# A change to a kernel

A Trainium2 kernel in raw Bass. Each change is traced through the code before it is run; then its result is given, and at the end why.

## The inputs

From the reference program:

~~~python
D_MODEL = 1024
BATCH = 1
SEQ = 1024
DEPTH = 1
DEC_BATCH = 8
DEC_SEQ = 16
PAST_LEN = 1024
CHUNK = 64
ML_HEADS = 4
ML_DH = D_MODEL // ML_HEADS
ML_W = ML_HEADS * ML_DH
CONV_CH = D_MODEL
CONV_W = 31
CONV_BUF = CONV_W - 1
XA_HEADS = 4
XA_DH = D_MODEL // XA_HEADS
XA_W = XA_HEADS * XA_DH
MEM_LEN = 256
N_BRANCH = 3
BRANCH_W = 1024
D_FF = -(-8 * D_MODEL // (3 * 256)) * 256
IN_SIZES = (ML_W, ML_W, ML_W, ML_W, ML_HEADS, ML_HEADS, 2 * CONV_CH, XA_W, N_BRANCH * D_MODEL)
N_IN = sum(IN_SIZES)
IN_SPLITS = tuple(int(s) for s in np.cumsum(IN_SIZES)[:-1])
RMS_EPS = 1e-6
LN_EPS = 1e-5
kernel_name = "hybrid_mlstm_conformer_memxattn_stream_step"
_drawn_inputs = setup_inputs
def setup_inputs(seed: int = 0) -> dict:
    key = jax.random.key(seed)
    ks = jax.random.split(key, 32)
    nrm = lambda k, shape, s: jax.random.normal(k, shape, jnp.float32) * s
    gain = lambda k, shape: 1.0 + 0.05 * jax.random.normal(k, shape, jnp.float32)
    f_bias = jnp.linspace(3.0, 6.0, ML_HEADS, dtype=jnp.float32)[None, :] + nrm(ks[0], (DEPTH, ML_HEADS), 0.1)
    i_bias = nrm(ks[1], (DEPTH, ML_HEADS), 0.1)
    return {
        "x_prompt": nrm(ks[2], (BATCH, SEQ, D_MODEL), 1.0),
        "x_sample": nrm(ks[3], (DEC_BATCH, DEC_SEQ, D_MODEL), 1.0),
        "mem_prompt": nrm(ks[4], (BATCH, MEM_LEN, D_MODEL), 1.0),
        "state_mlstm_c": nrm(ks[5], (DEPTH, DEC_BATCH, ML_HEADS, ML_DH, ML_DH), ML_DH ** -0.5),
        "state_mlstm_n": nrm(ks[6], (DEPTH, DEC_BATCH, ML_HEADS, ML_DH), 0.1),
        "state_mlstm_m": nrm(ks[7], (DEPTH, DEC_BATCH, ML_HEADS), 0.5),
        "state_conv": nrm(ks[8], (DEPTH, DEC_BATCH, CONV_BUF, CONV_CH), 0.5),
        "cache_mem_k": nrm(ks[9], (DEPTH, DEC_BATCH, MEM_LEN, XA_HEADS, XA_DH), 1.0),
        "cache_mem_v": nrm(ks[10], (DEPTH, DEC_BATCH, MEM_LEN, XA_HEADS, XA_DH), 1.0),
        "norm_mix_pre": gain(ks[11], (DEPTH, D_MODEL)),
        "norm_mix_post": gain(ks[12], (DEPTH, D_MODEL)),
        "norm_ffn_pre": gain(ks[13], (DEPTH, D_MODEL)),
        "norm_ffn_post": gain(ks[14], (DEPTH, D_MODEL)),
        "w_in": nrm(ks[15], (DEPTH, D_MODEL, N_IN), D_MODEL ** -0.5),
        "b_gate": jnp.concatenate([i_bias, f_bias], axis=-1),
        "mlstm_head_norm": gain(ks[16], (DEPTH, ML_W)),
        "conv_w": nrm(ks[17], (DEPTH, CONV_W, CONV_CH), CONV_W ** -0.5),
        "conv_b": nrm(ks[18], (DEPTH, CONV_CH), 0.02),
        "conv_ln_g": gain(ks[19], (DEPTH, CONV_CH)),
        "conv_ln_b": nrm(ks[20], (DEPTH, CONV_CH), 0.02),
        "mem_norm": gain(ks[21], (DEPTH, D_MODEL)),
        "w_mem_kv": nrm(ks[22], (DEPTH, D_MODEL, 2 * XA_W), D_MODEL ** -0.5),
        "w_branch": nrm(ks[23], (DEPTH, N_BRANCH, BRANCH_W, D_MODEL), BRANCH_W ** -0.5),
        "w_out": nrm(ks[24], (DEPTH, D_MODEL, D_MODEL), D_MODEL ** -0.5),
        "w_ffn_in": nrm(ks[25], (DEPTH, D_MODEL, 2 * D_FF), D_MODEL ** -0.5),
        "w_ffn_out": nrm(ks[26], (DEPTH, D_FF, D_MODEL), D_FF ** -0.5),
    }
def setup_inputs(seed=0):
    import zlib
    import numpy as np
    out = dict(_drawn_inputs(seed))
    spreads = {}
    factors = {'conv_ln_b': 4.655}
    for name, (base, spread) in spreads.items():
        noise = np.random.default_rng([zlib.crc32(name.encode()), seed]).standard_normal(out[name].shape)
        drawn = base * np.exp(spread * noise) if base else spread * noise
        out[name] = __import__('jax').numpy.asarray(drawn.astype(out[name].dtype))
    for name, factor in factors.items():
        out[name] = (out[name] * factor).astype(out[name].dtype)
    return out
~~~

## The kernel

This version passes the check below. Parts that the changes do not touch are left out, as marked.

~~~python
from contextlib import ExitStack
import concourse.bass as bass
from concourse import mybir
F32 = mybir.dt.float32
F32R = mybir.dt.float32r
ACT = mybir.ActivationFunctionType
ALU = mybir.AluOpType
AX_X = mybir.AxisListType.X
P = 128
D = 1024
KT = D // P
SEQ = 1024
NB, TS = 8, 16
NTOK = SEQ + NB * TS
NT = NTOK // P
NPT = SEQ // P
TC = NTOK // 3
H, DH = 4, 256
MEM = 256
CW = 31
CB = CW - 1
DFF = 2816
FT = DFF // P
FK = FT // 2
# ... lines 25 to 27 left out
RAW, SPLIT = 4, 2
GA, GB, QQ, KK, VV, OO, XQ, GT = 0, 8, 16, 24, 32, 40, 48, 56
NPROJ = 80
# ... lines 31 to 37 left out
CONV, MLSTM, XATT = 1, 0, 2
class Steps:
    def __init__(self, eng, sem):
        self.eng, self.sem, self.base, self.n = eng, sem, 0, 0
    def mark(self, ins):
        ins.then_inc(self.sem, 1)
        self.n += 1
    def wait(self, back=0):
        self.eng.wait_ge(self.sem, self.base + self.n - back)
# ... lines 47 to 56 left out
def hybrid_step(nc, a, o):
    ctx = ExitStack()
    with ctx:
        def sb(name, shape, dt=F32, scope=ctx):
            return scope.enter_context(nc.sbuf_tensor(name, shape, dt))
        def sem(name):
            return ctx.enter_context(nc.semaphore(name))
        A_hi, A_lo = sb("A_hi", [P, KT, NTOK], F32R), sb("A_lo", [P, KT, NTOK], F32R)
# ... lines 65 to 87 left out
        x_in = sb("x_in", [P, 2, D], F32, s_norm)
        sq = sb("sq", [P, D], F32, s_norm)
        x_s = sb("x_s", [P, 2, D], F32, s_norm)
# ... lines 91 to 93 left out
        x_T = sb("x_T", [P, 2, 4, P], F32, s_norm)
        vec_in = sb("vec_in", [7 * KT, P], F32, s_norm)
        tap_in = sb("tap_in", [124, 2, P], F32, s_norm)
        hist_in = stage[0:4 * CB, :, 0:D]
        mem_hi, mem_lo = sb("mem_hi", [P, KT, MEM], F32R, s_norm), sb("mem_lo", [P, KT, MEM], F32R, s_norm)
        s_norm.close()
        s_memkv = ExitStack()
        kv_T = sb("kv_T", [P, 2, MEM], F32, s_memkv)
# ... lines 102 to 119 left out
        EXT = CB + SEQ + NB * (CB + TS)
        ext = sb("ext", [P, 2, EXT], F32, s_conv)
        c_out = sb("c_out", [P, 2, NTOK], F32, s_conv)
        s_conv.close()
# ... lines 124 to 131 stand in the diff
        decay = sb("decay", [P, H, P], F32, s_ml)
# ... lines 133 to 138 stand in the diff
        Cb_T = sb("Cb_T", [P, 2, 2, E1], F32, s_ml)
        v_own = sb("v_own", [P, 2, DH], F32, s_ml)
        n_in = y_T[0:NB * H, 0, 0:2].rearrange("p k c -> p (k c)")
        n_T = sb("n_T", [P, 2, NB * H], F32, s_ml)
        n_cols = sb("n_cols", [P, KT], F32, s_ml)
        n_row = o_in[0:KT, 0]
        keep8 = sb("keep8", [NB, H], F32, s_ml)
        s_ml.close()
# ... lines 147 to 149 left out
        x2 = sb("x2", [P, 3, D], F32, s_ff)
        nat = sb("nat", [P, 3, D], F32, s_ff)
        post = sb("post", [P, 2, D], F32, s_ff)
        ff_tmp = sb("ff_tmp", [P, 4, TC], F32, s_ff)
        n_ss, n_v, n_r = (sb(n, [P, 9], F32, s_ff) for n in ("n_ss", "n_v", "n_r"))
        oT, th = ff_tmp[:, 0:2], ff_tmp[:, 2:4]
        n_junk = ff_tmp[:].rearrange("p a n -> p (a n)")[:, 0:D]
# ... lines 157 to 170 stand in the diff
        part_out = sb("part_out", [P, 2, NTOK], F32, s_br)
        s_ln = ExitStack()
        cT = sb("cT", [P, KT, NTOK], F32, s_ln)
        ln_x = sb("ln_x", [P, KT, TC], F32, s_ln)
        ln_r = sb("ln_r", [P, TC], F32, s_ln)
        s_ln.close()
        prev_in = sb("prev_in", [P, 2, NTOK], F32, s_br)
        s_br.close()
        proj_d = nc.dram_tensor("proj_d", (NPROJ, P, NTOK), F32, kind="Internal").ap()
        conv_d = nc.dram_tensor("conv_d", (KT, P, NTOK), F32, kind="Internal").ap()
        kvT_d = nc.dram_tensor("kvT_d", (2 * KT, P, MEM), F32, kind="Internal").ap()
# ... lines 182 to 184 left out
        def early_sem(name):
            early.append(early_sems.enter_context(nc.semaphore(name)))
            return early[-1]
        def clear_early(eng):
            eng.sem_clear(range(min(x.num for x in early), max(x.num for x in early) + 1))
        w_loaded = [sem(f"w_loaded{s}") for s in range(RAW)]
        w_hi_done, w_lo_done, w_used = sem("w_hi_done"), sem("w_lo_done"), sem("w_used")
        phase_done = sem("phase_done")
        act_steps, dve_steps, pool_steps = sem("act_steps"), sem("dve_steps"), sem("pool_steps")
# ... lines 194 to 196 left out
        w_br_v = a["w_branch"][0].rearrange("b (k p) c -> b p k c", p=P)
        w_out_v = a["w_out"][0].rearrange("(k p) c -> p k c", p=P)
        w_fi_v = a["w_ffn_in"][0].rearrange("(k p) c -> p k c", p=P)
        w_fo_v = a["w_ffn_out"][0].rearrange("(z k p) c -> z p k c", p=P, k=FK)
        def load_w(sp, u, s, src, kt=KT):
# ... lines 202 to 209 left out
        def split_lo(pool, u, s, kt=KT):
            pool.wait_ge(w_hi_done, u + 1)
            nc.gpsimd.tensor_tensor(w_lo[:, s % SPLIT, 0:kt], w_raw[:, s, 0:kt],
                                    w_hi[:, s % SPLIT, 0:kt].bitcast(F32), ALU.subtract).then_inc(w_lo_done, 1)
# ... lines 214 to 222 left out
            product(outs, w_hi[:, s % SPLIT], w_lo[:, s % SPLIT], mh, ml, kt, start, stop).then_inc(w_used, 1)
        def end_phase(eng, n):
            eng.drain().then_inc(phase_done, 1)
            eng.wait_ge(phase_done, 5 * n)
# ... lines 227 to 236 stand in the diff
        m_src = a["mem_prompt"][0].rearrange("(t p) d -> t p d", p=P)
        def sp_norm(sp):
            for s in range(RAW):
                load_w(sp, s, s, w_kv_v[:, :, s * P:(s + 1) * P])
# ... lines 241 to 248 left out
            sp.wait_ge(wif_zero, 1)
            for g in range(2):
                sp.dma_start(wif[:, :, 32 * g:32 * g + H], w_in_v[:, :, IF_COL + H * g:IF_COL + H * (g + 1)]).then_inc(wif_loaded, 16)
            def load_x(t, b, src):
                sp.wait_ge(x_scaled, t - 1)
                sp.dma_start(x_in[:, b], src).then_inc(x_loaded[b], 16)
            with sp.Fori(1, NPT // 2) as i:
                for b in range(2):
                    load_x(2 * i + b, b, x_src[bass.ds(2 * i + b, 1)].rearrange("a p d -> (a p) d"))
            load_x(NPT, 0, s_src)
            load_x(NPT + 1, 1, m_src[0])
# ... lines 260 to 266 stand in the diff
            for t, v in ((ident[:], 0.0), (sel[:], 0.0), (later[:], 0.0), (own[:], 1.0), (minus_half[:], -0.5), (ln_eps[:], LN_EPS)):
                steps.mark(nc.gpsimd.memset(t, v))
            steps.wait()
# ... lines 270 to 285 left out
            pool.sem_inc(consts_ready, 1)
            for s in range(SPLIT):
                split_lo(pool, s, s)
# ... lines 289 to 299 stand in the diff
            rstd(0, 0)
            rstd(1, 1)
            lo(0, lambda h: norm_dst(0, h))
            with pool.Fori(1, NPT // 2) as i:
                for b in range(2):
                    rstd(2 * i + b, b)
                    c = P * (2 * i + b - 1)
                    lo(2 * i + b - 1, lambda h: (A_hi[:, 4 * h:4 * h + 4, bass.ds(c, P)], A_lo[:, 4 * h:4 * h + 4, bass.ds(c, P)]))
            for t in range(NPT, N_IN):
                rstd(t, t % 2)
                lo(t - 1, lambda h: norm_dst(t - 1, h))
            lo(N_IN - 1, lambda h: norm_dst(N_IN - 1, h))
        def norm_dst(t, h):
            if t < NT:
                return A_hi[:, 4 * h:4 * h + 4, P * t:P * (t + 1)], A_lo[:, 4 * h:4 * h + 4, P * t:P * (t + 1)]
            c = P * (t - NT)
            return mem_hi[:, 4 * h:4 * h + 4, c:c + P], mem_lo[:, 4 * h:4 * h + 4, c:c + P]
        def act_norm(act):
# ... lines 318 to 320 left out
            act.wait_ge(wif_loaded, 32)
            nc.scalar.copy(wif_hi[:], wif[:]).then_inc(wif_hi_done, 1)
            def square(t, b, lap):
# ... lines 324 to 330 stand in the diff
                for h in range(2):
                    act.wait_ge(x_gained, 2 * t + h + 1)
                    act.wait_ge(wif_hi_done, 1)
                    nc.scalar.copy(dst(h), x_T[:, h]).then_inc(x_hi, 1)
            square(0, 0, 0)
            square(1, 1, 0)
            hi(0, lambda h: norm_dst(0, h)[0])
            with act.Fori(1, NPT // 2) as i:
                for b in range(2):
                    square(2 * i + b, b, i)
                    hi(2 * i + b - 1, lambda h: A_hi[:, 4 * h:4 * h + 4, bass.ds(P * (2 * i + b - 1), P)])
            for t in range(NPT, N_IN):
                square(t, t % 2, t // 2)
                hi(t - 1, lambda h: norm_dst(t - 1, h)[0])
            hi(N_IN - 1, lambda h: norm_dst(N_IN - 1, h)[0])
        def pe_norm(pe):
            pe.wait_ge(consts_ready, 1)
# ... lines 348 to 361 left out
            def turn(t, b):
                pe.wait_ge(x_scaled, t + 1)
# ... lines 364 to 374 left out
            for t in range(NPT, N_IN):
                turn(t, t % 2)
        def dve_norm(dve):
            steps = st["dve"] = Steps(dve, dve_steps)
            steps.mark(nc.vector.memset(mean_mat[:], 1.0 / D))
# ... lines 380 to 390 left out
            def scale(t, b):
                dve.wait_ge(x_sq, t + 1)
                nc.vector.tensor_scalar(x_r0[:, b:b + 1], x_ss[:, b:b + 1], 1.0 / D, RMS_EPS, ALU.mult, ALU.add).then_inc(x_var, 1)
                dve.wait_ge(x_rstd, t + 1)
                if not isinstance(t, int) or t > 1:
                    dve.wait_ge(x_turned, 2 * (t - 1))
                nc.vector.tensor_scalar(x_s[:, b], x_in[:, b], x_r[:, b:b + 1], None, ALU.mult).then_inc(x_scaled, 1)
# ... lines 398 to 418 stand in the diff
        NKV = 2 * KT
        def sp_memkv(sp):
            mk, mv = (o[n][0, 0].rearrange("(z m) h d -> m z (h d)", m=P) for n in ("p_mem_k", "p_mem_v"))
            def lap(g, dst, i, src):
                for s in range(RAW):
                    load_w(sp, KT * g + RAW * i + s + RAW, s, src(s))
                    sp.wait_ge(kv_nat_ready, KT * g + RAW * i + s + 1)
                    sp.dma_start(dst[:, :, bass.ds(P * (RAW * i + s), P)], kv_nat[:, s % 2]).then_inc(kv_stored[s % 2], 16)
            with sp.Fori(0, 2) as i:
                lap(0, mk, i, lambda s: w_kv_v[:, :, bass.ds(P * (RAW * (i + 1) + s), P)])
            lap(1, mv, 0, lambda s: w_kv_v[:, :, (12 + s) * P:(13 + s) * P])
            lap(1, mv, 1, lambda s: w_in_v[:, :, COLS[0][2] + s * P:COLS[0][2] + (s + 1) * P])
            for b in range(2):
                sp.wait_ge(kv_stored[b], 16 * NKV // 2)
        def kv_steps(eng, body, per=0):
            for s in range(RAW):
                body(s, 0, s)
            with eng.Fori(1, NKV // RAW) as i:
# ... lines 437 to 440 left out
        def act_memkv(act):
            def body(j, lap, s):
# ... lines 443 to 450 left out
                nc.scalar.copy(kv_T[:, s % 2], PS[:, s % 2, 0:MEM]).then_inc(kv_copied, 1)
                act.wait_ge(kv_copied, j + 1)
                dst = kvT_d[j] if isinstance(j, int) else kvT_d[bass.ds(j, 1)].rearrange("a p m -> (a p) m")
                act.dma_start(dst, kv_T[:, s % 2]).then_inc(kvT_stored[s % 2], 16)
# ... lines 455 to 477 left out
        def dve_memkv(dve):
            def body(j, lap, s):
# ... lines 480 to 482 left out
                nc.vector.tensor_copy(kv_nat[:, s % 2].rearrange("p z c -> p (z c)"), PS[:, 2 + s % 2, 0:MEM]).then_inc(kv_nat_ready, 1)
            kv_steps(dve, body)
        state_m_loaded, wif_used, gate_read = sem("state_m_loaded"), sem("wif_used"), sem("gate_read")
        g_dve, g_act, gate_turned, gates_done, m_stored = sem("g_dve"), sem("g_act"), sem("gate_turned"), sem("gates_done"), sem("m_stored")
        p_copied = sem("p_copied")
        stage_stored = [sem("stage_stored0"), sem("stage_stored1")]
        glu_loaded, c_stored = [sem("glu_loaded0"), sem("glu_loaded1")], [sem("c_stored0"), sem("c_stored1")]
        conv_done = sem("conv_done")
        cT_loaded, tail_turned, tail_read, tail_stored, hist_moved = sem("cT_loaded"), sem("tail_turned"), sem("tail_read"), sem("tail_stored"), sem("hist_moved")
        ln_mean, ln_centred, ln_sq, ln_var, ln_std, ln_scaled, ln_z, ln_tanh, ln_y, ln_hi, ln_lo = (
            sem(n) for n in ("ln_mean", "ln_centred", "ln_sq", "ln_var", "ln_std", "ln_scaled", "ln_z", "ln_tanh", "ln_y", "ln_hi", "ln_lo"))
# ... lines 494 to 509 left out
        def sp_proj(sp):
# ... lines 511 to 517 left out
            def load_glu(k, b):
                for g, t in enumerate((GA, GB)):
                    sp.dma_start(glu[:, b, g], dtile(proj_d, t + k)).then_inc(glu_loaded[b], 16)
# ... lines 521 to 564 left out
        def act_proj(act):
            def lap(i, func, scale, between=()):
                for s in range(RAW):
# ... lines 568 to 576 left out
                    act.dma_start(dtile(proj_d, j), stage[:, s % 2]).then_inc(stage_stored[s % 2], 16)
# ... lines 578 to 630 left out
        def pe_proj(pe):
# ... lines 632 to 672 left out
            def average(src, bank, done):
                for k in range(KT):
                    last = nc.tensor.matmul(PS[:, bank, 0:TC], mean_mat[:], src(k), start=k == 0, stop=k == KT - 1)
                last.then_inc(done, 1)
# ... lines 677 to 684 left out
        def dve_proj(dve):
            steps = st["dve"]
            dve.sem_inc(c_stored[0], 16)
            dve.sem_inc(c_stored[1], 16)
# ... lines 689 to 702 left out
            nc.vector.scalar_tensor_tensor(out=g_f[:], in0=g_f[:], scalar=0.0, in1=g_a[:], op0=ALU.min, op1=ALU.subtract).then_inc(g_dve, 1)
# ... lines 704 to 706 left out
            nc.vector.tensor_tensor(g_i[:], g_i[:], g_b[:], ALU.subtract).then_inc(g_dve, 1)
# ... lines 708 to 710 left out
            for n, r in ((0, P), (1, TS)):
                lo = NPT * n
# ... lines 713 to 737 left out
            dve.sem_inc(gates_done, 1)
# ... lines 739 to 743 left out
            with dve.Fori(0, KT // 2) as i:
                steps.enter(i, 2 * (4 + 2 * CW))
                for b in range(2):
# ... lines 747 to 757 left out
                    for e, c, n in ((ep, cp, SEQ), (es, cs, TS)):
                        src = e[:, 0:n] if n == SEQ else e[:, :, 0:n]
                        steps.mark(nc.vector.tensor_scalar(c, src, tap_scalar(0, k), cols[:, V_CB, bass.ds(k, 1)], ALU.mult, ALU.add))
# ... lines 761 to 766 left out
                    ut = u_tail[:, bass.ds(k, 1)].rearrange("p k n -> p (k n)")
# ... lines 768 to 771 left out
            for g in range(2):
                for h in range(2):
                    dve.wait_ge(tail_turned, 2 * g + h + 1)
                    dst, src = (tail_p, PS[0:CB, 6 + h]) if g == 0 else (tail_s, PS[:, 6 + h])
                    nc.vector.tensor_copy(dst[:, 512 * h:512 * (h + 1)], src).then_inc(tail_read, 1)
            with dve.Fori(0, 3) as c:
                steps.enter(c, 1)
                dve.wait_ge(ln_mean, c + 1)
                nc.vector.tensor_tensor(cut(cT, c), cut(cT, c), PS[:, 6, 0:TC].unsqueeze(1).broadcast_to([P, KT, TC]),
                                        ALU.subtract).then_inc(ln_centred, 1)
# ... lines 782 to 789 left out
        def act_ln(act):
            for c in range(3):
                act.wait_ge(ln_y, c + 1)
                nc.scalar.copy(cut(A_hi, c), cut(cT, c)).then_inc(ln_hi, 1)
        def pool_ln(pool):
            pool.wait_ge(ln_hi, 2)
            nc.gpsimd.tensor_tensor(cut(A_lo, 1), cut(cT, 1), cut(A_hi, 1).bitcast(F32), ALU.subtract).then_inc(ln_lo, 1)
        def dve_ln(dve):
            for c in (0, 2):
                dve.wait_ge(ln_hi, c + 1)
                nc.vector.tensor_tensor(cut(A_lo, c), cut(cT, c), cut(A_hi, c).bitcast(F32), ALU.subtract).then_inc(ln_lo, 1)
        gate_loaded, part_stored = [sem("gate_loaded0"), sem("gate_loaded1")], [sem("part_stored0"), sem("part_stored1")]
        part_done, part_mul = sem("part_done"), sem("part_mul")
        prev_loaded = [sem("prev_loaded0"), sem("prev_loaded1")]
        ORDER = (CONV, MLSTM, XATT)
        def br_laps(eng, n, body):
            if n == 0:
# ... lines 807 to 813 stand in the diff
                    load_w(sp, U_BR + J + RAW, s, src(s))
                    if J > 1:
                        sp.wait_ge(part_done, J - 1)
# ... lines 817 to 822 stand in the diff
            lap(1, next_src)
            for b in range(2):
                sp.wait_ge(part_done, KT * n + KT - 1 + b)
                sp.dma_start(part_d[KT - 2 + b], part_out[:, b]).then_inc(part_stored[b], 16)
            for b in range(2):
                sp.wait_ge(part_stored[b], 16 * 4 * (n + 1))
# ... lines 829 to 862 left out
        qk_loaded, vo_loaded = [sem("qk_loaded0"), sem("qk_loaded1")], sem("vo_loaded")
        (ml_M, ml_S, ml_turn, ml_D, ml_exp, ml_v1, ml_kw, ml_o, ml_sT, ml_intra, ml_U, ml_inter, ml_num, ml_rden, ml_sq,
         ml_var, ml_pow, ml_y, ml_upd, ml_state, ml_yT, ml_gain, ml_hi, ml_lo, ml_init) = (
            sem(n) for n in ("ml_M", "ml_S", "ml_turn", "ml_D", "ml_exp", "ml_v1", "ml_kw", "ml_o", "ml_sT", "ml_intra", "ml_U",
                             "ml_inter", "ml_num", "ml_rden", "ml_sq", "ml_var", "ml_pow", "ml_y", "ml_upd", "ml_state",
                             "ml_yT", "ml_gain", "ml_hi", "ml_lo", "ml_init"))
        n_loaded, cb_loaded, cb_stored = sem("n_loaded"), [sem(f"cb_loaded{s}") for s in range(4)], [sem("cb_stored0"), sem("cb_stored1")]
        sc_T, sc_CT, sc_own, sc_upd, sc_new, sc_qm, sc_n, fin_stored = (
            sem(n) for n in ("sc_T", "sc_CT", "sc_own", "sc_upd", "sc_new", "sc_qm", "sc_n", "fin_stored"))
        nf_turn, nf_copied, nu_done, nu_new, fc_turn, fc_copied = (
            sem(n) for n in ("nf_turn", "nf_copied", "nu_done", "nu_new", "fc_turn", "fc_copied"))
        SB = NPT
        cb_in = [x.rearrange("p (n z a) c -> p n z (a c)", n=2, z=2)[:, n] for x in (q_in[:, 1], o_in) for n in range(2)]
        cb_new = k_in[:, 1].rearrange("p (n z a) c -> p n z (a c)", n=2, z=2)
        nb_in = v_in[0:NB].rearrange("p k c -> p (k c)").rearrange("p (h d) -> p h d", h=H)
        def tok(t):
            return slice(P * t, P * (t + 1)) if isinstance(t, int) else bass.ds(P * t, P)
        def ml_tiles(eng, chunk, steps=None, per=0):
            chunk(0, 0, 0)
            with eng.Fori(0, (NPT - 2) // 2) as i:
                if steps:
                    steps.enter(i, 2 * per)
                chunk(2 * i + 1, 1, i)
                chunk(2 * i + 2, 0, i + 1)
# ... lines 887 to 906 stand in the diff
                load(2 * i + 3, 1)
            load(SB, 0)
            sp.wait_ge(ml_turn, 3 * (SB + 1))
            sp.dma_start(nb_in, a["state_mlstm_n"][0]).then_inc(n_loaded, 16)
            sp.wait_ge(ml_inter, H * NPT)
            def c_dram(t, b, h):
                v = t[0, b].rearrange("h (z e) d -> h e z d", z=2)
                return v[h] if isinstance(h, int) else v[bass.ds(h, 1)].rearrange("h e z d -> (h e) z d")
# ... lines 915 to 937 left out
        def fc_out(h):
            return (q_in if h < 2 else k_in)[:, 0].rearrange("p (n z a) c -> p n z (a c)", n=2, z=2)[:, h % 2]
        def pe_mlstm(pe):
            def scores(t, b, uses):
                first = isinstance(t, int) and t == 0
                def state_read(banks):
                    if not first:
                        pe.wait_ge(ml_state, KT * (t - 1) + banks)
                state_read(2)
                for h in range(H):
                    last = nc.tensor.matmul(PS[:, 1, P * h:P * (h + 1)], sel[:, h], M_rows[:, tok(t)], start=True, stop=True)
                last.then_inc(ml_M, 1)
                pe.wait_ge(qk_loaded[b], 32 * (uses + 1))
                for h in range(H):
                    for z in range(2):
                        last = nc.tensor.matmul(PS[:, 0, P * h:P * (h + 1)], k_in[:, b, 2 * h + z], q_in[:, b, 2 * h + z],
                                                start=z == 0, stop=z == 1)
                last.then_inc(ml_S, 1)
                pe.wait_ge(vo_loaded, 32 * (t + 1))
                for n, src in enumerate((v_in, o_in, k_in[:, b])):
# ... lines 958 to 960 left out
                    last.then_inc(ml_turn, 1)
# ... lines 962 to 993 left out
            pe.wait_ge(n_loaded, 16)
# ... lines 995 to 1050 left out
        def act_mlstm(act):
            def hi(t):
                for n in range(2):
                    act.wait_ge(ml_gain, 2 * t + n + 1)
                    act.wait_ge(gates_done, 1)
                    nc.scalar.copy(A_hi[:, 4 * n:4 * n + 4, tok(t)], y_T[:, n]).then_inc(ml_hi, 1)
            def front(t):
                act.wait_ge(ml_turn, 3 * t + 1)
# ... lines 1059 to 1066 left out
                act.wait_ge(ml_turn, 3 * t + 3)
# ... lines 1068 to 1087 left out
            with act.Fori(0, H) as h:
                for b in range(NB):
# ... lines 1090 to 1093 left out
                    nc.scalar.copy(Cb_T[:, b % 2, :, DH:E1], n_T[:, :, bass.ds(H * b + h, 1)]).then_inc(sc_CT, 1)
# ... lines 1095 to 1112 left out
        def pool_mlstm(pool):
            def chunk(t, b=0, uses=0):
                pool.wait_ge(ml_var, t + 1)
                nc.gpsimd.tensor_tensor(hr[:], hr0[:], minus_half[:], ALU.pow).then_inc(ml_pow, 1)
                for n in range(2):
                    pool.wait_ge(ml_hi, 2 * t + n + 1)
                    pool.wait_ge(gates_done, 1)
                    nc.gpsimd.tensor_tensor(A_lo[:, 4 * n:4 * n + 4, tok(t)], y_T[:, n], A_hi[:, 4 * n:4 * n + 4, tok(t)].bitcast(F32),
                                            ALU.subtract).then_inc(ml_lo, 1)
            pool.sem_inc(ml_lo, 2)
# ... lines 1123 to 1125 left out
        def dve_mlstm(dve):
            steps = st["dve"]
            def gain(t):
                for n in range(2):
                    dve.wait_ge(ml_yT, 2 * t + n + 1)
                    dve.wait_ge(ml_lo, 2 * t + n + 1)
# ... lines 1132 to 1134 left out
            def front(t, b, mask):
# ... lines 1136 to 1138 left out
                dve.wait_ge(ml_turn, 3 * t + 2)
# ... lines 1140 to 1181 left out
            dve.sem_inc(ml_init, 1)
# ... lines 1183 to 1189 left out
            dve.sem_inc(sc_CT, 2)
            for b in range(2):
                dve.sem_inc(cb_stored[b], 16)
            with dve.Fori(0, H) as h:
                for z in range(2):
                    last = nc.vector.tensor_copy(qm[:, z].rearrange("p (b r) -> p b r", b=NB)[:, :, 0:TS],
                                                 q_in[:, 0, bass.ds(2 * h + z, 1)].rearrange("p k (b r) -> p (k b) r", b=NB))
                last.then_inc(sc_qm, 1)
                for b in range(NB):
# ... lines 1199 to 1201 left out
                    nc.vector.tensor_scalar(v_own[:, b % 2], v1[:, bass.ds(h, 1), 0:DH].rearrange("p h d -> p (h d)"), own[:, b:b + 1], None,
# ... lines 1203 to 1208 left out
            dve.wait_ge(n_loaded, 32)
# ... lines 1210 to 1224 left out
                                           in1=PS[:, 2 + b % 2].rearrange("p (z d) -> p z d", z=2), op0=ALU.mult, op1=ALU.add).then_inc(sc_new, 1)
        xq_loaded, mkv_loaded = [sem("xq_loaded0"), sem("xq_loaded1")], sem("mkv_loaded")
        (xa_S, xa_max, xa_exp, xa_p, xa_pT, xa_copied, xa_y, xa_half, xa_hi, xa_lo) = (
            sem(n) for n in ("xa_S", "xa_max", "xa_exp", "xa_p", "xa_pT", "xa_copied", "xa_y", "xa_half", "xa_hi", "xa_lo"))
# ... lines 1229 to 1264 stand in the diff
                if not isinstance(t, int) or t > 1:
                    pe.wait_ge(xa_exp, t - 1)
                for h in range(H):
                    for z in range(2):
                        last = nc.tensor.matmul(PS[:, 2 * b + h // 2, MEM * (h % 2):MEM * (h % 2 + 1)], xq_in[:, b, 2 * h + z],
                                                mk_T[:, 2 * h + z], start=z == 0, stop=z == 1)
                last.then_inc(xa_S, 1)
# ... lines 1272 to 1279 left out
            def out(t, b):
# ... lines 1281 to 1283 left out
                for k in range(KT):
                    for m in range(2):
                        last = nc.tensor.matmul(PS[:, 6 + k // 4, P * (k % 4):P * (k % 4 + 1)], mv[:, m, P * k:P * (k + 1)],
# ... lines 1287 to 1309 left out
            def k_turn(b, s, lap):
                pe.wait_ge(cache_loaded[s], 16 * (lap + 1))
                for g in range(2):
# ... lines 1313 to 1319 left out
                    last.then_inc(ck_turn, 1)
# ... lines 1321 to 1341 left out
            with pe.Fori(0, NB // 4) as i:
                for s in range(4):
                    b = 4 * i + s
                    pe.wait_ge(cache_loaded[s], 16 * (NB // 4 + i + 1))
                    for k in range(KT):
                        for m in range(2):
                            last = nc.tensor.matmul(PS[:, 6 + k // 4, bass.ds(P * (k % 4) + TS * b, TS)], cache_in[:, s, m, P * k:P * (k + 1)],
                                                    prob_T[:, 0, m, k // 2, bass.ds(TS * b, TS)], start=m == 0, stop=m == 1)
                    last.then_inc(cv_used, 1)
        def act_xattn(act):
            def probs(t, b, ready):
# ... lines 1353 to 1355 left out
                for h in range(H):
                    last = nc.scalar.activation(prob[:, b, h], PS[:, 2 * b + h // 2, MEM * (h % 2):MEM * (h % 2 + 1)], ACT.Exp,
# ... lines 1358 to 1364 left out
            def hi(t):
                for n in range(2):
                    act.wait_ge(xa_half, 2 * t + n + 1)
                    act.wait_ge(gates_done, 1)
                    nc.scalar.copy(A_hi[:, 4 * n:4 * n + 4, tok(t)], xa_T[:, n]).then_inc(xa_hi, 1)
# ... lines 1370 to 1385 left out
            def keys(b, s):
                act.wait_ge(ck_turn, 2 * b + 1)
                if not isinstance(b, int) or b > 1:
                    act.wait_ge(ck_used, b - 1)
                nc.scalar.copy(ck_T[s][:, 0:4].rearrange("p (a k) m -> p a (k m)", a=2), PS[:, 4:6]).then_inc(ck_a, 1)
            keys(0, 0)
            keys(1, 1)
# ... lines 1393 to 1401 stand in the diff
                for n in range(2):
                    pool.wait_ge(xa_hi, 2 * t + n + 1)
                    pool.wait_ge(gates_done, 1)
                    nc.gpsimd.tensor_tensor(A_lo[:, 4 * n:4 * n + 4, tok(t)], xa_T[:, n], A_hi[:, 4 * n:4 * n + 4, tok(t)].bitcast(F32),
                                            ALU.subtract).then_inc(xa_lo, 1)
            with pool.Fori(0, NPT) as t:
                lo(t)
            lo(SB)
        def dve_xattn(dve):
# ... lines 1411 to 1421 left out
            def half(t, sem_, count):
                dve.wait_ge(sem_, count)
                for n in range(2):
                    if not isinstance(t, int) or t > 0:
                        dve.wait_ge(xa_lo, 2 * t + n - 1)
                    nc.vector.tensor_scalar(xa_T[:, n].rearrange("p k c -> p (k c)"), PS[:, 6 + n], 0.5, None, ALU.mult).then_inc(xa_half, 1)
            maxima(0, 0, xa_S, 1)
            norm(0, 0)
            maxima(1, 1, xa_S, 2)
            norm(1, 1)
            for t in (2, 3):
                maxima(t, t % 2, xa_S, t + 1)
                norm(t, t % 2)
                half(t - 2, xa_y, t - 1)
            with dve.Fori(2, NPT // 2) as i:
                steps.enter(i - 2, 2)
                for b in range(2):
                    t = 2 * i + b
                    maxima(t, b, xa_S, t + 1)
# ... lines 1441 to 1445 left out
            def own_queries(b, s):
# ... lines 1447 to 1450 left out
                nc.vector.tensor_copy(xqm[:, s, :, c], xq_in[:, 0, :, c]).then_inc(ck_q, 1)
            def keys(b, s):
                dve.wait_ge(ck_turn, 2 * b + 2)
                nc.vector.tensor_copy(ck_T[s][:, 4:8].rearrange("p (a k) m -> p a (k m)", a=2), PS[:, 6:8]).then_inc(ck_d, 1)
            dve.wait_ge(xq_loaded[0], 16 * (NPT // 2 + 1))
# ... lines 1456 to 1468 left out
        x2_loaded, post_loaded, mix_loaded, y_stored = sem("x2_loaded"), sem("post_loaded"), [sem(f"mix_loaded{r}") for r in range(4)], sem("y_stored")
        mix_hi, mix_lo = sem("mix_hi"), sem("mix_lo")
        f_copied, f_turned, f_nat = sem("f_copied"), sem("f_turned"), sem("f_nat")
        n_sq, n_var, n_pow, n_post, n_x2, n_xs, n_turned, n_gain, n_hi, n_lo, n_y = (
            sem(n) for n in ("n_sq", "n_var", "n_pow", "n_post", "n_x2", "n_xs", "n_turned", "n_gain", "n_hi", "n_lo", "n_y"))
        f_th, f_v, f_g, f_hi, f_lo = sem("f_th"), sem("f_v"), sem("f_g"), sem("f_hi"), sem("f_lo")
# ... lines 1475 to 1482 left out
        def sp_ffn(sp):
# ... lines 1484 to 1507 left out
            for third in range(3):
# ... lines 1509 to 1518 left out
                for s in range(RAW):
                    load_w(sp, unit(third, KT + 2 * FT + s), s, ffn_out_src(0, s), FK)
                for i in range(OUT_LAPS):
                    if third < 2:
                        mix_round(third + 1, i)
                    for s in range(RAW):
                        if i < OUT_LAPS - 1:
                            load_w(sp, unit(third, KT + 2 * FT + RAW * (i + 1) + s), s, ffn_out_src(i + 1, s), FK)
# ... lines 1527 to 1529 left out
        def thirds_of(eng, body):
            with eng.Fori(0, 2) as third:
                body(third, False)
            body(2, True)
        def pe_ffn(pe):
# ... lines 1535 to 1541 left out
            def third_of(third, last):
# ... lines 1543 to 1557 left out
                        t.then_inc(n_turned, 1)
                with pe.Fori(0, IN_LAPS) as i:
                    pe.wait_ge(n_lo, HALVES * third + HALVES + 2)
                    for s in range(RAW):
# ... lines 1562 to 1571 stand in the diff
                                 lambda k, c, z=z: G_hi[:, FK * z + k], lambda k, c, z=z: G_lo[:, FK * z + k], FK, z == 0, z == 1)
                        if z and not (first and s == 1):
                            turn(third, KT + c - 1, 1 - s // 2)
                out_lap(0, True)
# ... lines 1576 to 1579 left out
        def act_ffn(act):
# ... lines 1581 to 1591 left out
            def gate(third, p, b):
                act.wait_ge(f_lo, FT * third + p + 1)
                nc.scalar.activation(th[:, b], PS[:, 2 * b, 0:TC], ACT.Tanh, scale=0.5).then_inc(f_th, 1)
            def hi(third, p, b):
                act.wait_ge(f_g, FT * third + p + 3)
                act.wait_ge(gates_done, 1)
                d = G_hi[:, p] if isinstance(p, int) else G_hi[:, bass.ds(p, 1)].rearrange("p f n -> p (f n)")
                nc.scalar.copy(d, th[:, b]).then_inc(f_hi, 1)
            def third_of(third, last):
# ... lines 1601 to 1615 left out
                def in_lap(i, first, end):
# ... lines 1617 to 1648 left out
            act.sem_inc(n_sq, 1)
# ... lines 1650 to 1652 left out
        def pool_ffn(pool):
            def mix_round(third, r):
                pool.wait_ge(mix_hi, 4 * third + r + 1)
                nc.gpsimd.tensor_tensor(m_lo[:, 2 * r:2 * r + 2], mix_in[:, 2 * r:2 * r + 2], m_hi[:, 2 * r:2 * r + 2].bitcast(F32), ALU.subtract).then_inc(mix_lo, 1)
# ... lines 1657 to 1659 left out
            def lo(third, p, b):
                pool.wait_ge(f_hi, FT * third + p + 1)
                pool.wait_ge(gates_done, 1)
                h, l = (t[:, p] if isinstance(p, int) else t[:, bass.ds(p, 1)].rearrange("p f n -> p (f n)") for t in (G_hi, G_lo))
                nc.gpsimd.tensor_tensor(l, th[:, b], h.bitcast(F32), ALU.subtract).then_inc(f_lo, 1)
            def third_of(third, last):
# ... lines 1666 to 1669 left out
                for n in range(3):
                    for h in range(2):
                        pool.wait_ge(n_hi, HALVES * third + 2 * n + h + 1)
                        m = (slice(None), slice(4 * h, 4 * h + 4), slice(P * n, P * (n + 1)))
                        nc.gpsimd.tensor_tensor(m_lo[m], nT[:, h], m_hi[m].bitcast(F32), ALU.subtract).then_inc(n_lo, 1)
# ... lines 1675 to 1693 left out
            pool.sem_inc(n_lo, 2)
            pool.sem_inc(f_lo, 2)
# ... lines 1696 to 1698 left out
        def dve_ffn(dve):
# ... lines 1700 to 1705 left out
            def variance(third, n):
                dve.wait_ge(n_sq, NORMS * third + n + 2)
                nc.vector.tensor_scalar(n_v[:, n:n + 1], n_ss[:, n:n + 1], 1.0 / D, RMS_EPS, ALU.mult, ALU.add).then_inc(n_var, 1)
# ... lines 1709 to 1721 left out
            def third_of(third, last):
# ... lines 1723 to 1742 left out
                with dve.Fori(0, FT // 2) as i:
# ... lines 1744 to 1754 left out
            for x in (f_copied, f_turned, f_nat, f_g):
                dve.sem_inc(x, 2)
            dve.sem_inc(n_y, 1)
            for r in (1, 3):
                dve.wait_ge(mix_hi, r + 1)
                nc.vector.tensor_tensor(m_lo[:, 2 * r:2 * r + 2], mix_in[:, 2 * r:2 * r + 2], m_hi[:, 2 * r:2 * r + 2].bitcast(F32),
                                        ALU.subtract).then_inc(mix_lo, 1)
# ... lines 1762 to 1764 left out
        def _(sp):
            sp_norm(sp)
            end_phase(sp, 1)
            sp_memkv(sp)
# ... lines 1769 to 1778 stand in the diff
            end_phase(sp, 6)
            sp_ffn(sp)
        @block.scalar
        def _(act):
            act_norm(act)
            end_phase(act, 1)
# ... lines 1785 to 1875 left out
~~~

## The check

Each version is built for the chip and then run in the instruction-level simulator with its race detector on. The run must end, and the outputs must be finite and agree with the reference within bounds. A version can fail by a data race, a semaphore race, a deadlock, NaN or inf, wrong values, a read of memory that it has not written, or a refusal by the build. The simulator fills memory that was never written with NaN and refuses most reads of bytes that still belong to an earlier tile. The race detector takes semaphore waits and drains, with what follows from them, as order. Queue order serves between TensorE's matmuls and transposes, except in the row-tile case below; on another engine it does not order a compute instruction's write after an earlier compute instruction's read, whatever the distance. It also counts as data races, when nothing orders them, two engines on one PSUM bank and 32-partition quadrant, reads included; two matmuls from different row tiles of one tiling mode into one bank and quadrant; and two Pool instructions in which different Q7 cores both read or both write the same 16 partitions, the cores being counted from each operand's start partition. A wait on an engine's compute instruction covers its earlier compute instructions. Most reads of SBUF or PSUM bytes last written under another tensor's name are refused, padding included.

## Change 1, to the kernel above

~~~diff
--- before.py
+++ after.py
@@ -124,8 +124,6 @@
         s_early.close()
         s_ml = ExitStack()
         E1 = DH + 1
-        q_in, k_in = sb("q_in", [P, 2, KT, P], F32, s_ml), sb("k_in", [P, 2, KT, P], F32, s_ml)
-        v_in, o_in = sb("v_in", [P, KT, P], F32, s_ml), sb("o_in", [P, KT, P], F32, s_ml)
         v1 = sb("v1", [P, H, E1], F32, s_ml)
         oy = sb("oy", [P, 2, H, DH], F32, s_ml)
         kw = sb("kw", [P, H, DH], F32, s_ml)
@@ -133,6 +131,8 @@
         sT = sb("sT", [P, H, P], F32, s_ml)
         num = sb("num", [P, H, E1], F32, s_ml)
         C_T = sb("C_T", [P, H, 2, E1], F32, s_ml)
+        q_in, k_in = sb("q_in", [P, 2, KT, P], F32, s_ml), sb("k_in", [P, 2, KT, P], F32, s_ml)
+        v_in, o_in = sb("v_in", [P, KT, P], F32, s_ml), sb("o_in", [P, KT, P], F32, s_ml)
         y_T = sb("y_T", [P, 2, 4, P], F32, s_ml)
         den, rden, ssq, hr0, hr, hs = (sb(n, [P, H], F32, s_ml) for n in ("den", "rden", "ssq", "hr0", "hr", "hs"))
         qm = sb("qm", [P, 2, NB * (P + TS)], F32, s_ml)
@@ -157,14 +157,14 @@
         nT = u_tail[:].rearrange("p k n -> p (k n)")[:, 0:D].rearrange("p (n k c) -> p n k c", n=2, k=4)
         s_ff.close()
         s_xa = ExitStack()
-        xq_in = sb("xq_in", [P, 2, KT, P], F32, s_xa)
-        mk_T, mv = sb("mk_T", [P, KT, MEM], F32, s_xa), sb("mv", [P, 2, D], F32, s_xa)
         prob = sb("prob", [P, 2, H, MEM], F32, s_xa)
         prob_T = sb("prob_T", [P, 2, 2, H, P], F32, s_xa)
         xa_T = sb("xa_T", [P, 2, 4, P], F32, s_xa)
         cache_in = sb("cache_in", [P, 4, 2, D], F32, s_xa)
         xqm = prob_T[:].rearrange("p b m h j -> p b (m h) j")
         smax, ssum, rsum = (sb(n, [P, 2, H], F32, s_xa) for n in ("smax", "ssum", "rsum"))
+        xq_in = sb("xq_in", [P, 2, KT, P], F32, s_xa)
+        mk_T, mv = sb("mk_T", [P, KT, MEM], F32, s_xa), sb("mv", [P, 2, D], F32, s_xa)
         s_xa.close()
         s_br = ExitStack()
         gate_in = sb("gate_in", [P, 2, NTOK], F32, s_br)
@@ -227,10 +227,10 @@
         wif_lo_done = sem("wif_lo_done")
         vec_loaded, tap_loaded, hist_loaded, wif_loaded = (early_sem(n) for n in ("vec_loaded", "tap_loaded", "hist_loaded", "wif_loaded"))
         consts_ready, vec_T, vec_copied, hist_Tr = (early_sem(n) for n in ("consts_ready", "vec_T", "vec_copied", "hist_Tr"))
-        wif_zero, wif_hi_done = sem("wif_zero"), sem("wif_hi_done")
+        wif_zero, wif_hi_done = early_sem("wif_zero"), early_sem("wif_hi_done")
         x_loaded = [early_sem("x_loaded0"), early_sem("x_loaded1")]
         x_sq, x_scaled, x_turned, x_gained, x_hi, x_lo = (early_sem(n) for n in ("x_sq", "x_scaled", "x_turned", "x_gained", "x_hi", "x_lo"))
-        x_var, x_rstd = early_sem("x_var"), early_sem("x_rstd")
+        x_var, x_rstd, x_lo0 = early_sem("x_var"), early_sem("x_rstd"), early_sem("x_lo0")
         N_IN = NT + MEM // P
         x_src = a["x_prompt"][0].rearrange("(t p) d -> t p d", p=P)
         s_src = a["x_sample"].rearrange("b t d -> (b t) d")
@@ -260,7 +260,7 @@
             load_x(NPT + 2, 0, m_src[1])
         def pool_norm(pool):
             steps = st["pool"] = Steps(pool, pool_steps)
-            pool.sem_inc(x_lo, 2)
+            pool.sem_inc(x_lo, 1)
             steps.mark(nc.gpsimd.memset(wif[:], 0.0))
             pool.wait_ge(pool_steps, 1)
             pool.sem_inc(wif_zero, 1)
@@ -289,11 +289,10 @@
             pool.wait_ge(wif_hi_done, 1)
             nc.gpsimd.tensor_tensor(wif_lo[:], wif[:], wif_hi[:].bitcast(F32), ALU.subtract).then_inc(wif_lo_done, 1)
             def lo(t, dst):
-                for h in range(2):
-                    pool.wait_ge(x_hi, 2 * t + h + 1)
-                    d_hi, d_lo = dst(h)
-                    pool.wait_ge(consts_ready, 1)
-                    nc.gpsimd.tensor_tensor(d_lo, x_T[:, h], d_hi.bitcast(F32), ALU.subtract).then_inc(x_lo, 1)
+                pool.wait_ge(x_hi, 2 * t + 2)
+                d_hi, d_lo = dst(1)
+                pool.wait_ge(consts_ready, 1)
+                nc.gpsimd.tensor_tensor(d_lo, x_T[:, 1], d_hi.bitcast(F32), ALU.subtract).then_inc(x_lo, 1)
             def rstd(t, b):
                 pool.wait_ge(x_var, t + 1)
                 nc.gpsimd.tensor_tensor(x_r[:, b:b + 1], x_r0[:, b:b + 1], minus_half[:, 0:1], ALU.pow).then_inc(x_rstd, 1)
@@ -324,7 +323,8 @@
                 act.wait_ge(x_loaded[b], 16 * (lap + 1))
                 if not isinstance(t, int) or t:
                     act.wait_ge(x_sq, t)
-                    act.wait_ge(x_scaled, t)
+                if not isinstance(t, int) or t > 1:
+                    act.wait_ge(x_scaled, t - 1)
                 act.wait_ge(wif_hi_done, 1)
                 nc.scalar.activation(sq[:], x_in[:, b], ACT.Square, accum_out=x_ss[:, b:b + 1]).then_inc(x_sq, 1)
             def hi(t, dst):
@@ -398,21 +398,30 @@
             def gain(t, b, v):
                 for h in range(2):
                     dve.wait_ge(x_turned, 2 * t + h + 1)
-                    dve.wait_ge(x_lo, 2 * t + h + 1)
+                    dve.wait_ge(x_lo if h else x_lo0, t + 1)
                     nc.vector.tensor_tensor(x_T[:, h], PS[:, 2 * b + h].rearrange("p (k c) -> p k c", k=4),
                                             cols[:, v, 4 * h:4 * h + 4].unsqueeze(2).broadcast_to([P, 4, P]),
                                             ALU.mult).then_inc(x_gained, 1)
+            def lo(t, d_hi, d_lo):
+                dve.wait_ge(x_hi, 2 * t + 1)
+                nc.vector.tensor_tensor(d_lo, x_T[:, 0], d_hi.bitcast(F32), ALU.subtract).then_inc(x_lo0, 1)
+            dve.sem_inc(x_lo0, 1)
             scale(0, 0)
             scale(1, 1)
             gain(0, 0, V_MIX)
+            lo(0, *norm_dst(0, 0))
             with dve.Fori(1, NPT // 2) as i:
                 for b in range(2):
                     scale(2 * i + b, b)
                     gain(2 * i + b - 1, 1 - b, V_MIX)
+                    c = P * (2 * i + b - 1)
+                    lo(2 * i + b - 1, A_hi[:, 0:4, bass.ds(c, P)], A_lo[:, 0:4, bass.ds(c, P)])
             for t in range(NPT, N_IN):
                 scale(t, t % 2)
                 gain(t - 1, (t - 1) % 2, V_MIX if t - 1 < NT else V_MEM)
+                lo(t - 1, *norm_dst(t - 1, 0))
             gain(N_IN - 1, (N_IN - 1) % 2, V_MEM)
+            lo(N_IN - 1, *norm_dst(N_IN - 1, 0))
         kv_copied, kv_turned, kv_nat_ready = early_sem("kv_copied"), early_sem("kv_turned"), early_sem("kv_nat_ready")
         kvT_stored = [early_sem("kvT_stored0"), early_sem("kvT_stored1")]
         kv_stored = [early_sem("kv_stored0"), early_sem("kv_stored1")]
@@ -807,7 +816,7 @@
                 body(0)
             with eng.Fori(0 if n else 1, 2) as i:
                 body(i)
-        def sp_branch(sp, n, next_src):
+        def sp_branch(sp, n, next_src, ahead=None):
             def lap(i, src):
                 for s in range(RAW):
                     J = KT * n + RAW * i + s
@@ -817,6 +826,8 @@
                         if RAW * i + s > 1:
                             sp.dma_start(part_d[RAW * i + s - 2], part_out[:, s % 2]).then_inc(part_stored[s % 2], 16)
                     sp.dma_start(gate_in[:, s % 2], proj_d[GT + KT * ORDER[n] + RAW * i + s]).then_inc(gate_loaded[s % 2], 16)
+                    if RAW * i + s == 5 and ahead:
+                        ahead(sp)
                     if n:
                         sp.dma_start(prev_in[:, s % 2], part_d[RAW * i + s]).then_inc(prev_loaded[s % 2], 16)
             lap(0, lambda s: w_br_v[ORDER[n]][:, :, (RAW + s) * P:(RAW + s + 1) * P])
@@ -887,20 +898,22 @@
             if steps:
                 steps.leave((NPT - 2) // 2)
             chunk(NPT - 1, 1, (NPT - 1) // 2)
+        def proj_tiles(first, t):
+            return proj_d[first:first + KT, :, tok(t)].rearrange("k p n -> p k n")
+        def sp_mlstm_ahead(sp):
+            for dst, first, done in ((q_in[:, 0], QQ, qk_loaded[0]), (k_in[:, 0], KK, qk_loaded[0]), (v_in[:], VV, vo_loaded),
+                                     (o_in[:], OO, vo_loaded), (q_in[:, 1], QQ, qk_loaded[1]), (k_in[:, 1], KK, qk_loaded[1])):
+                sp.dma_start(dst, proj_tiles(first, 1 if done is qk_loaded[1] else 0)).then_inc(done, 16)
+            sp.dma_start(n_in, a["state_mlstm_n"][0].rearrange("b h d -> (b h) d")).then_inc(n_loaded, 16)
         def sp_mlstm(sp):
-            def tiles(first, t):
-                return proj_d[first:first + KT, :, tok(t)].rearrange("k p n -> p k n")
             def load(t, b):
-                if not isinstance(t, int) or t > 0:
-                    sp.wait_ge(ml_turn, 3 * t)
-                sp.dma_start(v_in[:], tiles(VV, t)).then_inc(vo_loaded, 16)
-                sp.dma_start(o_in[:], tiles(OO, t)).then_inc(vo_loaded, 16)
+                sp.wait_ge(ml_turn, 3 * t)
+                sp.dma_start(v_in[:], proj_tiles(VV, t)).then_inc(vo_loaded, 16)
+                sp.dma_start(o_in[:], proj_tiles(OO, t)).then_inc(vo_loaded, 16)
                 if not isinstance(t, int) or t > 1:
                     sp.wait_ge(ml_inter, H * (t - 1))
-                sp.dma_start(q_in[:, b], tiles(QQ, t)).then_inc(qk_loaded[b], 16)
-                sp.dma_start(k_in[:, b], tiles(KK, t)).then_inc(qk_loaded[b], 16)
-            sp.dma_start(n_in, a["state_mlstm_n"][0].rearrange("b h d -> (b h) d")).then_inc(n_loaded, 16)
-            load(0, 0)
+                    sp.dma_start(q_in[:, b], proj_tiles(QQ, t)).then_inc(qk_loaded[b], 16)
+                    sp.dma_start(k_in[:, b], proj_tiles(KK, t)).then_inc(qk_loaded[b], 16)
             load(1, 1)
             with sp.Fori(0, (NPT - 2) // 2) as i:
                 load(2 * i + 2, 0)
@@ -1229,36 +1242,42 @@
         cache_loaded = [sem(f"cache_loaded{s}") for s in range(4)]
         ck_turn, ck_a, ck_d, ck_q, ck_used, cv_used = (sem(n) for n in ("ck_turn", "ck_a", "ck_d", "ck_q", "ck_used", "cv_used"))
         ck_T = (mk_T, mv[:].rearrange("p z c -> p (z c)").rearrange("p (k m) -> p k m", k=KT))
-        def sp_xattn(sp):
+        def cache(eng, name, b, slot):
+            v = a[name][0].rearrange("b (z m) h d -> b m z (h d)", m=P)
+            v = v[b] if isinstance(b, int) else v[bass.ds(b, 1)].rearrange("b m z c -> (b m) z c")
+            eng.dma_start(cache_in[:, slot], v).then_inc(cache_loaded[slot], 16)
+        def values(eng, b):
+            if b < 4:
+                eng.wait_ge(ck_turn, 2 * (NB - 3 + b))
+            else:
+                eng.wait_ge(cv_used, b - 3)
+            cache(eng, "cache_mem_v", b, b % 4)
+        def load_xq(sp, t, b):
+            if not isinstance(t, int) or t > 1:
+                sp.wait_ge(xa_S, t - 1)
+            sp.dma_start(xq_in[:, b], proj_d[XQ:XQ + KT, :, tok(t)].rearrange("k p n -> p k n")).then_inc(xq_loaded[b], 16)
+        def sp_xattn_ahead(sp):
+            load_xq(sp, 0, 0)
             sp.dma_start(mk_T[:], kvT_d[0:KT].rearrange("k p m -> p k m")).then_inc(mkv_loaded, 16)
             sp.dma_start(mv[:], o["p_mem_v"][0, 0].rearrange("(z m) h d -> m z (h d)", m=P)).then_inc(mkv_loaded, 16)
+            load_xq(sp, 1, 1)
+        def sp_xattn(sp):
             def load(t, b):
-                if not isinstance(t, int) or t > 1:
-                    sp.wait_ge(xa_S, t - 1)
-                sp.dma_start(xq_in[:, b], proj_d[XQ:XQ + KT, :, tok(t)].rearrange("k p n -> p k n")).then_inc(xq_loaded[b], 16)
-            def cache(name, b, slot):
-                v = a[name][0].rearrange("b (z m) h d -> b m z (h d)", m=P)
-                v = v[b] if isinstance(b, int) else v[bass.ds(b, 1)].rearrange("b m z c -> (b m) z c")
-                sp.dma_start(cache_in[:, slot], v).then_inc(cache_loaded[slot], 16)
-            load(0, 0)
-            load(1, 1)
+                load_xq(sp, t, b)
             with sp.Fori(1, NPT // 2) as i:
                 load(2 * i, 0)
                 load(2 * i + 1, 1)
             load(SB, 0)
             for b in range(4):
-                cache("cache_mem_k", b, b)
+                cache(sp, "cache_mem_k", b, b)
             with sp.Fori(1, NB // 4) as i:
                 for s in range(4):
                     sp.wait_ge(ck_turn, 2 * (4 * i + s - 3))
-                    cache("cache_mem_k", 4 * i + s, s)
-            for b in range(4):
-                sp.wait_ge(ck_turn, 2 * (NB - 3 + b))
-                cache("cache_mem_v", b, b)
-            with sp.Fori(1, NB // 4) as i:
-                for s in range(4):
-                    sp.wait_ge(cv_used, 4 * i + s - 3)
-                    cache("cache_mem_v", 4 * i + s, s)
+                    cache(sp, "cache_mem_k", 4 * i + s, s)
+            for b in (0, 2):
+                values(sp, b)
+            for b in (4, 6):
+                values(sp, b)
         def pe_xattn(pe):
             def scores(t, b, lap):
                 pe.wait_ge(xq_loaded[b], 16 * (lap + 1))
@@ -1393,9 +1412,13 @@
             with act.Fori(1, NB // 2) as i:
                 for s in range(2):
                     keys(2 * i + s, s)
+            for b in (1, 3):
+                values(act, b)
             act.wait_ge(ck_used, NB)
             probs(SB, 0, 0)
             turned(SB, 0)
+            for b in (5, 7):
+                values(act, b)
             hi(SB)
         def pool_xattn(pool):
             def lo(t):
@@ -1562,10 +1585,11 @@
                         if s % 2 == 0:
                             pe.wait_ge(f_g, FT * third + 2 * i + s // 2 + 1)
                         use_unit(pe, unit(third, KT + s) + RAW * i, s, [PS[:, s, 0:TC]], lambda k, c: m_hi[:, k], lambda k, c: m_lo[:, k])
-                pe.wait_ge(f_lo, FT * third + FT + 2)
                 def out_lap(i, first):
                     for s in range(RAW):
                         c, z = 2 * i + s // 2, s % 2
+                        if first and s < 2:
+                            pe.wait_ge(f_lo, FT * third + FK * (z + 1) + 2)
                         if z == 0:
                             pe.wait_ge(f_copied, TILES * third + KT + c + 1)
                         use_unit(pe, unit(third, KT + 2 * FT + s) + RAW * i, s, [PS[:, 4 + s // 2, 0:TC]],
@@ -1769,10 +1793,10 @@
             end_phase(sp, 2)
             sp_proj(sp)
             end_phase(sp, 3)
-            sp_branch(sp, 0, lambda s: w_br_v[ORDER[1]][:, :, s * P:(s + 1) * P])
+            sp_branch(sp, 0, lambda s: w_br_v[ORDER[1]][:, :, s * P:(s + 1) * P], sp_mlstm_ahead)
             end_phase(sp, 4)
             sp_mlstm(sp)
-            sp_branch(sp, 1, lambda s: w_br_v[ORDER[2]][:, :, s * P:(s + 1) * P])
+            sp_branch(sp, 1, lambda s: w_br_v[ORDER[2]][:, :, s * P:(s + 1) * P], sp_xattn_ahead)
             end_phase(sp, 5)
             sp_xattn(sp)
             sp_branch(sp, 2, lambda s: w_out_v[:, :, s * P:(s + 1) * P])
~~~

### Trace

1. Hunks in order.
- s_ml: `q_in, k_in, v_in, o_in` move behind `C_T`.
- s_xa: `xq_in, mk_T, mv` move behind `smax, ssum, rsum`.
- `wif_zero, wif_hi_done` become early semaphores; `x_lo0` is new.
- pool_norm: `x_lo` seeded with 1, `lo` handles half 1 only.
- square: `x_scaled` wait becomes t-1 for t>1.
- dve_norm: new `lo` for half 0.
- sp_branch: `ahead` at tile 5; `sp_mlstm_ahead` in branch 0, `sp_xattn_ahead` in branch 1.
- sp_mlstm: tile 0, q/k of tile 1 and `n_in` leave the phase.
- xattn: value loads divided, sp takes 0,2,4,6 and act 1,3,5,7.
- pe_ffn: the `f_lo` wait is split in two.

2. Layout, bytes per partition from the common base of the closed scopes (s_ml, s_xa, s_br all start where the preceding one was closed).
- s_br: gate_in 0-9216, part_out 9216-18432, prev_in 18432-27648 (cT 18432-55296 shares it).
- New s_ml: v1 0-4112, oy -12320, kw -16416, decay -18464, sT -20512, num -24624, C_T -32864, q_in -41056, k_in -49248, v_in -53344, o_in -57440, y_T -61536, then the small tiles, qm, Cb_T, v_own, n_T up to about 77400.
- New s_xa: prob 0-8192, prob_T 8192-16384, xa_T 16384-20480, cache_in 20480-53248, three small tiles -53344, xq_in -61536, mk_T -69728, mv -77920.
Sizes are permuted, so no space question arises.

3. Norm phase, half 0. gain(0) waits `x_lo0` >= 1, met by `dve.sem_inc(x_lo0, 1)`. gain(t) waits t+1, that is the seed plus lo(0..t-1). lo(t-1) waited for `x_hi` >= 2(t-1)+1, so act has read `x_T[:, 0]` too. Half 1: seed 1, `x_lo` >= t+1 means pool lo(t-1) is done, itself behind x_hi 2t. At t=5 both counts need 6. The last is t=10: 11 is reached after lo(9). Cycle question: dve runs scale(t), gain(t-1), lo(t-1); act runs square(t), hi(t-1); square(t+1) needs scale(t-1), which is earlier. No cycle.

4. square(t) without x_scaled >= t. It writes `x_ss[:, b]`, last read by the variance of t-2. `x_scaled` >= t-1 means scale(t-2) finished and covers that read. `sq` is ordered by x_sq >= t. `load_x` for t+2 waits x_scaled t+1, which is behind x_sq t+1. Closed.

5. Early semaphores. Every printed wait on `wif_zero` and `wif_hi_done` is in phase 1. The old `sem(...)` call stood between early ones, inside the cleared min-to-max range if numbers are handed out in order, so a wait after the clear would already have hung. Hidden waits on `x_lo` cannot be seen; outside `gain` none is printed.

6. `sp_mlstm_ahead` in branch 0, J=5. SP has waited part_done >= 4. It writes 32832-61504, where cT was. Is cT still read by act_ln, pool_ln or dve_ln? A finished part tile needs a product over A_lo of all thirds, behind `ln_lo`. gate_in and part_out end below 18432. Counts: qk_loaded[0]=32, vo_loaded=32, qk_loaded[1]=32. load(1,1) waits ml_turn 3 and loads only v and o, since q and k are under `t > 1`. They agree with `32 * (uses + 1)` and `32 * (t + 1)`.

7. mlstm followed by branch 1, no barrier between. gate_in J=8 (0-4608) now lies over v1 and oy. Does SP know they are finished? In the old layout prev_in J=8 (18432-23040) lay over o_in (20480-24576), whose `cb_in` slots the last `sc_new` reads, and no wait stands between the gate_in and prev_in loads. So SP was already behind the last sc_new. `gain` waits `ml_yT`, behind the PE's reading of y; that SP is behind gain(SB) too is likely, and rests on left-out lines. The stores from q_in, which the old gate_in covered, are behind the final C_T turns whose data they store. The hidden lines 915-937 hold these waits.

8. `sp_xattn_ahead`, J=13, part_done >= 12. It writes 53344-77920: the end of o_in, y_T, qm, Cb_T. Branch 1 products follow ml_hi and ml_lo and earlier PE work. kvT_d and p_mem_v were stored in phase 2. Branch 1 itself ends at 27648. Closed.

9. Value loads. Slot 1, b=1: act waits ck_turn 12, so PE has turned key b=5 out of slot 1. b=3 waits 16. act's b=5 waits cv_used 2, b=7 waits 4; PE needs turned(SB), already issued by act. SP: b=0 waits 10, b=2 waits 14, b=4 waits cv_used 1, b=6 waits cv_used 3. No cycle.

10. xattn followed by branch 2, again without a barrier. The last thing SP knows is cv_used >= 3. What follows is fully printed in sp_branch: `load_w(sp, U_BR + J + RAW, ...)`, `sp.wait_ge(part_done, J - 1)`, gate_in, prev_in. For J=16 the wait is part_done >= 15, for J=17 it is 16: both counts come from branch 1 alone. Then `prev_in[:, 0]` is written at 18432-23040. Under the new layout that is xa_T[:, 1] (18432-20480) and the start of `cache_in[:, 0]` (20480-28672).
`cache_in[:, 0]` has just received value b=4 by SP's own DMA, and PE reads it at `cache_in[:, s, m, ...]` for b=4, finishing at cv_used 5. SP waited only for 3. Nor did SP wait for `cache_loaded[0]`, so the two DMA writes are unordered as well; the Trainium skill's DMA page states that DMAs on the same queue are not ordered and only the completion semaphore orders them. xa_T[:, 1] is still to be written by half(SB) and read by hi(SB) and pool lo(SB).

11. Can load_w close it? Its body (202-209) is left out. It refills w_raw slot 0, whose natural condition is that unit U_BR+16 has been split. Splits run SPLIT=2 units ahead of use (pool_norm splits units 0 and 1 before any product), so units U_BR+16 and 17 would be split at the end of branch 1, before xattn. That gives no order after cv_used 5. J=17 also writes gate_in[:, 1] 4608-9216, over prob_T[:, 0] from 8192, read by PE until cv_used 8, and prev_in[:, 1] over cache_in slot 0.
In the old layout cache_in began at 45056 and prob_T at 32768, beyond 27648, so nothing there needed such a wait.

12. FFN: z=0 reads G[0..10], wait FT*third+13 is the seed 2 plus 11; z=1 waits 24. Both cover their tiles.

13. Ranking. The norm split, prefetch counts and FFN waits hold. The fault met first is step 10: the prev_in load of branch 2 against PE reads and the DMA write of `cache_in[:, 0]`, together with xa_T. It depends only on missing waits. A refused read of overwritten bytes would be the consequence on some timings; an unordered access pair is the forecast. The remaining doubt is the hidden load_w body.

Verdict before the run: it fails with a data race (chance of passing: 12 in 100).

### Result

The version failed with a data race.

~~~text
RaceCondition: Single-core race (core 0)
WRITE(prev_in) without proper synchronization with prior op READ(xa_T) which is Pool instruction #200, but this WRITE is only synchronized with Pool instructions through #198. The current op is SDMA packets on HWDGE queue of SP (qSPDynamicHW) engines 0,1,2,3,4,5,6,7,8,9,10,11,12,13,14,15 (#367 on engine 0).
Prior Instruction I-4364 :  PL TensorTensor out=[dt.float32r@A_lo_set:R[Pool_tmp_4371][[9216, 128], [1152, 4], [1, 128]]] in=[dt.float32@xa_T_set+512:[[1024, 128], [1, 512]], dt.float32@A_hi_set:R[Pool_tmp_4369][[9216, 128], [1152, 4], [1, 128]]] op=AluOpType.subtract  update:S[xa_lo]++1
Current Instruction I-928 :  SP DMACopy out=[dt.float32@prev_in_set:[[2304, 128], [1, 1152]]] in=[dt.float32@part_d_set:[[1152, 128], [1, 1152]]] queue=qSPDynamicHW mode=Copy oob_is_err=True cce_op=AluOpType.bypass single_packet=False ant_dge_precooked=True  update:S[prev_loaded0]+=16
~~~

## Trying a fix

Step 10 found it: `prev_in[:, 0]` of J=16 lies over `xa_T[:, 1]`. The register offset puts Pool #200 in the loop, so it is tile 7's second subtract (`xa_lo` 16); #198 is 14. SP needs `xa_lo` 18, which also follows the remaining `cache_in` and `prob_T` reads.

~~~diff
--- before.py
+++ after.py
@@ -1279,4 +1279,5 @@
             for b in (4, 6):
                 values(sp, b)
+            sp.wait_ge(xa_lo, 2 * (SB + 1))
         def pe_xattn(pe):
             def scores(t, b, lap):
~~~

`xa_lo` has no printed seed and gains two per tile, so nine tiles give 18. The last subtract follows `xa_hi` and `xa_half`, and likely `cv_used` 8 through the left-out call of `half` for SB. SP issues all its value loads first, and ACT issues 5 and 7 before `hi(SB)`, so no cycle appears. The layout is unchanged. A fault in branch 2 or the FFN could still have been hidden. Chance of passing: 87 in 100.

The patched version passed the check.

The run confirms that the added `xa_lo` wait removes the race and brings no deadlock; the patched version was not run on a chip. It cures the fault. That the count also follows the `cache_in` and `prob_T` reads rests on the left-out call of `half` for SB, as the forecast says but the cause does not. It gives up overlap: branch 2's first `load_w`, which does not touch these bytes, now waits too.

## Why change 1 failed

The rule is the check's: semaphore waits and drains make order, and a count that earlier work already meets orders nothing after it. Before the change `xa_T` lay at 40960-45056 and `cache_in` from 45056, both beyond the branch buffers' end at 27648. A chip could be harmed too: the Trainium skill's architecture overview calls unsynchronised concurrent access to the same memory a real hazard.

The trace in hindsight. Steps 10 and 11 decided it: none of SP's waits at the start of branch 2 covers the end of xattn. The message names the `xa_T` pair, which step 10 listed after `cache_in`, and an earlier tile's subtract than the `lo(SB)` that the step named.

Step 10's "What follows is fully printed in sp_branch" holds only for the lines of `sp_branch` itself: the body of `load_w` is left out, as step 11 says. The result settles that doubt, since no order came from it.

Step 11's "so nothing there needed such a wait" is right that no later wait was needed, but its reason is incomplete. In the old layout `prob` began at 24576, under `prev_in[:, 1]` at 23040-27648, and `mk_T` and `mv`, reused as `ck_T`, lay below 24576. There SP's last wait, `cv_used` >= 4, stood behind PE's work on the keys and likely behind its turns of `prob`.

Step 6's "It writes 32832-61504, where cT was" is inexact: the loads start at 32864 and end at 58464, since `n_in` takes only 1024 bytes of `y_T`, and from 55296 they lie over `ln_x`, which the step did not check. The runs reported nothing there. Step 8's "the end of `o_in`" is inexact too: `o_in` lies at 53344-57440, so loads from 53344 cover all of it, and past `Cb_T` they also lie over `v_own` and `n_T`.

Step 7 rests on left-out waits. The failing run reported nothing at that hand-over, and the patched version passed with it unchanged.

To carry over. When a change reorders buffers in a scope whose bytes a later scope reuses without a barrier, recompute the byte ranges. For each new overlap, check that the waits of the engine that writes it next cover the last reads and writes of the earlier tiles, by every engine and DMA.
